# A change to a kernel

A Trainium2 kernel in Tile. Each change is traced through the code before it is run; then its result is given, and at the end why.

## The inputs

From the reference program:

~~~python
D_MODEL = 1024
BATCH = 1
SEQ = 4096
DEPTH = 1
A_DK = 128
A_DV = 128
A_HEADS = D_MODEL // (2 * A_DV)
CONV_K = 4
B_DK = 128
B_DV = 128
B_HEADS = D_MODEL // (2 * B_DV)
ROPE_BASE = 10000.0
CHUNK = 64
N_GROUPS = 8
EXPERTS_PER_GROUP = 8
N_EXPERTS = N_GROUPS * EXPERTS_PER_GROUP
TOP_K = 2
D_EXPERT = 256
EPS = 1e-6
A_QK = A_HEADS * A_DK
A_V = A_HEADS * A_DV
A_CONV = 2 * A_QK + A_V
B_QK = B_HEADS * B_DK
B_V = B_HEADS * B_DV
D_MIX = A_V + B_V
IN_SIZES = (A_QK, A_QK, A_V, A_V, A_HEADS, A_HEADS, B_QK, B_QK, B_V, B_V)
D_IN = sum(IN_SIZES)
kernel_name = "hybrid_deltanet_retention_hmoe"
_drawn_inputs = setup_inputs
def setup_inputs(seed: int = 0) -> dict:
    key = jax.random.key(seed)
    ks = jax.random.split(key, 20)
    f32 = jnp.float32
    def nrm(k, shape, scale):
        return jax.random.normal(k, shape, f32) * scale
    def gain(k, shape):
        return 1.0 + 0.02 * jax.random.normal(k, shape, f32)
    x = nrm(ks[0], (BATCH, SEQ, D_MODEL), 1.0)
    attn_norm = gain(ks[1], (DEPTH, D_MODEL))
    w_in = nrm(ks[2], (DEPTH, D_MODEL, D_IN), D_MODEL ** -0.5)
    conv_a = nrm(ks[3], (DEPTH, CONV_K, A_CONV), CONV_K ** -0.5)
    a_log = jnp.log(jax.random.uniform(ks[4], (DEPTH, A_HEADS), f32, 1.0, 16.0))
    dt = jnp.exp(jax.random.uniform(ks[5], (DEPTH, A_HEADS), f32, math.log(1e-3), math.log(1e-1)))
    dt_bias = dt + jnp.log(-jnp.expm1(-dt))
    norm_a = gain(ks[6], (DEPTH, A_DV))
    norm_b = gain(ks[7], (DEPTH, B_V))
    w_out = nrm(ks[8], (DEPTH, D_MIX, D_MODEL), D_MIX ** -0.5)
    ffn_norm = gain(ks[9], (DEPTH, D_MODEL))
    w_router_group = nrm(ks[10], (DEPTH, D_MODEL, N_GROUPS), D_MODEL ** -0.5)
    w_router_expert = nrm(ks[11], (DEPTH, D_MODEL, N_EXPERTS), D_MODEL ** -0.5)
    w_gate = nrm(ks[12], (DEPTH, N_EXPERTS, D_MODEL, D_EXPERT), D_MODEL ** -0.5)
    w_up = nrm(ks[13], (DEPTH, N_EXPERTS, D_MODEL, D_EXPERT), D_MODEL ** -0.5)
    w_down = nrm(ks[14], (DEPTH, N_EXPERTS, D_EXPERT, D_MODEL), D_EXPERT ** -0.5)
    final_norm = gain(ks[15], (D_MODEL,))
    return {"x": x, "attn_norm": attn_norm, "w_in": w_in, "conv_a": conv_a,
            "a_log": a_log, "dt_bias": dt_bias, "norm_a": norm_a, "norm_b": norm_b,
            "w_out": w_out, "ffn_norm": ffn_norm, "w_router_group": w_router_group,
            "w_router_expert": w_router_expert, "w_gate": w_gate, "w_up": w_up,
            "w_down": w_down, "final_norm": final_norm}
def setup_inputs(seed=0):
    import zlib
    import numpy as np
    out = dict(_drawn_inputs(seed))
    spreads = {}
    factors = {'norm_a': 14.963, 'norm_b': 15.061, 'final_norm': 8.196, 'ffn_norm': 5.98}
    for name, (base, spread) in spreads.items():
        noise = np.random.default_rng([zlib.crc32(name.encode()), seed]).standard_normal(out[name].shape)
        drawn = base * np.exp(spread * noise) if base else spread * noise
        out[name] = jnp.asarray(drawn.astype(out[name].dtype))
    for name, factor in factors.items():
        out[name] = (out[name] * factor).astype(out[name].dtype)
    return out
~~~

## The kernel

This version passes the check below. Parts that the changes do not touch are left out, as marked.

~~~python
import math
from contextlib import ExitStack
import numpy as np
import concourse.bass as bass
import concourse.tile as tile
from concourse import mybir
F32 = mybir.dt.float32
F32R = mybir.dt.float32r
BF = mybir.dt.bfloat16
I32 = mybir.dt.int32
AF = mybir.ActivationFunctionType
OP = mybir.AluOpType
PSUM = bass.MemoryType.PSUM
DRAM = bass.MemoryType.DRAM
P = 128
D = 1024
KC = D // P
T = 512
# ... lines 19 to 24 left out
NEXP, NGRP, EPG, DE = 64, 8, 8, 256
LEVELS = (1, 2, 4, 8, 16, 32, 64)
C_ID, C_UT, C_ONE, C_NEG = 0, 128, 256, 384
# ... lines 28 to 31 left out
C_N = C_CB + 512
def constants(S):
    i = np.arange(P)
    J, I = np.meshgrid(i, i, indexing="ij")
# ... lines 36 to 48 left out
    pos = np.arange(S, dtype=np.float32)
# ... lines 50 to 54 left out
def rows(ap, off, pat):
    return bass.AP(tensor=ap.tensor, offset=ap.offset + off, ap=pat)
def mixer(tc, x, attn_norm, w_in, conv_a, a_log, dt_bias, norm_a, norm_b, cst, rope, mixed):
    nc = tc.nc
    S = x.shape[-2]
    DIN = w_in.shape[-1]
    with ExitStack() as ctx:
        cp = ctx.enter_context(tc.tile_pool(name="c", bufs=1))
        wp = ctx.enter_context(tc.tile_pool(name="w", bufs=2))
        xp = ctx.enter_context(tc.tile_pool(name="x", bufs=2))
        hp = ctx.enter_context(tc.tile_pool(name="h", bufs=1))
        gp = ctx.enter_context(tc.tile_pool(name="g", bufs=2))
        sp = ctx.enter_context(tc.tile_pool(name="s", bufs=2))
        pacc = ctx.enter_context(tc.tile_pool(name="pa", bufs=2, space=PSUM))
        ptr = ctx.enter_context(tc.tile_pool(name="pt", bufs=2, space=PSUM))
        psm = ctx.enter_context(tc.tile_pool(name="ps", bufs=4, space=PSUM))
        C = cp.tile([P, C_N], F32, name="cst")
        nc.sync.dma_start(C, cst)
        ident = C[:, C_ID:C_ID + P]
# ... lines 74 to 80 left out
        pp = ptr.tile([P, 512], F32, name="tr")
# ... lines 82 to 104 left out
        def load_w(c0, n):
            wh = wp.tile([P, KC, 264], F32R, name="wh")
            wl = wp.tile([P, KC, 264], F32R, name="wl")
            for k in range(KC):
                if k % 4 == 0:
                    raw = wp.tile([P, 4, 264], F32, name="wraw")
                    nc.sync.dma_start(raw[:, :, :n], rows(w_in, c0 + k * P * DIN, [[DIN, P], [P * DIN, 4], [1, n]]))
                sc = pcol[:, 48 + k:49 + k]
# ... lines 113 to 134 left out
        def silu_gate(a, nrm, n):
            th = gp.tile([P, 256], F32, name="th", bufs=1)
# ... lines 137 to 141 left out
        def norm_out(po, e, gs, t0, col):
            ss = sp.tile([P, 2], F32, name="ss", bufs=4)
            jk = sp.tile([P, P], BF, name="jk", bufs=2)
# ... lines 145 to 153 left out
        for sb in range(S // T):
            t0 = sb * T
            st = sp.tile([P, 8], F32, name="st")
# ... lines 157 to 165 left out
                    tr = ptr.tile([P, 4, P], F32, name="tr")
# ... lines 167 to 242 left out
def gdn_pair(tc, sb, pr, co, gs, qkv, vt, L):
    nc = tc.nc
    sp, gp, ptr, psm, ex, Sa = L["sp"], L["gp"], L["ptr"], L["psm"], L["ex"], L["Sa"]
    ident, neg, C, norm_out = L["ident"], L["neg"], L["C"], L["norm_out"]
    BETA, GC, NEGC, EGC, DEC, ELAST = range(6)
    t0 = sb * T
    col = lambda w, c, h: co[:, w, 4 * c + h:4 * c + h + 1]
# ... lines 250 to 254 left out
    jk = sp.tile([P, P], BF, name="jk", bufs=2)
    for i, h in enumerate(hs):
        tr = ptr.tile([P, NT, P], F32, name="tr")
# ... lines 258 to 262 left out
        tr = ptr.tile([P, NT, P], F32, name="tr")
# ... lines 264 to 276 left out
    at, qd, am = [], [], []
    for i, h in enumerate(hs):
        tr = ptr.tile([P, NT, P], F32, name="tr")
# ... lines 280 to 283 left out
        tr = ptr.tile([P, NT, P], F32, name="tr")
# ... lines 285 to 293 left out
        a_ = gp.tile([P, NT, P], F32, name="at")
# ... lines 295 to 308 left out
    X, U = [None, None], [None, None]
    idb = ident[:, None, :].to_broadcast([P, NT, P])
    for li, m in enumerate(LEVELS):
        lv = C[:, C_LV + li * P:C_LV + li * P + P][:, None, :].to_broadcast([P, NT, P])
        mts = []
        for i in range(2):
            mt = gp.tile([P, NT, P], F32, name="mt", bufs=2)
            nc.gpsimd.tensor_tensor(mt, at[i], lv, op=OP.mult)
            mts.append(mt)
        for i in range(2):
# ... lines 319 to 321 left out
                tr = ptr.tile([P, NT, P], F32, name="tr")
                for c in range(NT):
                    nc.tensor.transpose(tr[:, c], u[:, c], ident)
                xx = gp.tile([P, NT, P], F32, name="X")
# ... lines 326 to 331 left out
            ws = gp.tile([P, NT, P], F32, name="ws")
# ... lines 333 to 366 left out
def ret_pair(tc, sb, pr, L):
    nc = tc.nc
    sp, gp, ptr, psm, Sb = L["sp"], L["gp"], L["ptr"], L["psm"], L["Sb"]
    ident, utri, C, norm_out = L["ident"], L["utri"], L["C"], L["norm_out"]
# ... lines 371 to 376 left out
    for c0 in (QB, KB):
        w = load_w(c0 + 256 * pr, 256)
        for i in range(NT):
            a = proj_n(w, i, 256)[:, :256].rearrange("p (h s d) -> p h s d", h=2, s=2)
            b = sp.tile([P, 2, 2, 64], F32, name="rb")
# ... lines 382 to 384 left out
            nc.vector.tensor_tensor(o.rearrange("p h s d -> p (h s) d"), a.rearrange("p h s d -> p (h s) d"),
                                    cos[:, None, :].to_broadcast([P, 4, 64]), op=OP.mult)
            for s in range(2):
                nc.vector.tensor_tensor(b[:, :, s], a[:, :, 1 - s], sin[:, s:s + 1].to_broadcast([P, 2, 64]), op=OP.mult)
            nc.gpsimd.tensor_tensor(o.rearrange("p h s d -> p (h s d)"), o.rearrange("p h s d -> p (h s d)"),
                                    b.rearrange("p h s d -> p (h s d)"), op=OP.add)
            qk.append(o.rearrange("p h s d -> p h (s d)"))
    vs = []
    w = load_w(VB + 256 * pr, 256)
    for i in range(NT):
        a = proj_n(w, i, 256)
        v = gp.tile([P, 2, P], F32, name="rv", bufs=5)
        for j, h in enumerate(hs):
            nc.scalar.activation(v[:, j], a[:, j * P:j * P + P], AF.Copy, scale=C[:, C_CV + h:C_CV + h + 1])
        vs.append(v)
    w = load_w(GB + 256 * pr, 256)
    gs = []
    for i in range(NT):
        a = proj_n(w, i, 256)
        gs.append(silu_gate(a, nrow[:, 128 + 256 * pr:384 + 256 * pr].rearrange("p (a b) -> p a b", a=1), 1))
    for c in range(NT):
        q, k = qk[c], qk[NT + c]
        tr = ptr.tile([P, 4, P], F32, name="tr")
        for j in range(2):
            nc.tensor.transpose(tr[:, j], q[:, j], ident)
            nc.tensor.transpose(tr[:, 2 + j], k[:, j], ident)
        qkt = gp.tile([P, 4, P], F32, name="qkt")
        nc.scalar.activation(qkt, tr, AF.Copy)
# ... lines 413 to 415 left out
        am = gp.tile([P, 2, P], F32, name="ram")
        nc.vector.tensor_tensor(am, pA, utri[:, None, :].to_broadcast([P, 2, P]), op=OP.mult)
        po = psm.tile([P, 2, P], F32, name="sm")
        for j, h in enumerate(hs):
            nc.tensor.matmul(po[:, j], qkt[:, j], Sb[:, h], start=True, stop=False)
            nc.tensor.matmul(po[:, j], am[:, j], vs[c][:, j], start=False, stop=True)
        pS = psm.tile([P, 2, P], F32, name="sm")
        for j, h in enumerate(hs):
            nc.tensor.matmul(pS[:, j], k[:, j], vs[c][:, j], start=True, stop=True)
        s = Sb[:, hs[0]:hs[0] + 2]
        nc.vector.tensor_tensor(s, pS, s, op=OP.add)
# ... lines 427 to 439 stand in the diff
    c = np.zeros((P, C2_N), np.float32)
    c[:64, C2_LT:C2_LT + 64] = i[None, :64] < i[:64, None]
    c[:, C2_I64:C2_I64 + 64] = i[None, :64]
    c[:, C2_TH:C2_TH + 32] = 128.0 * i[None, :32]
    c[:, C2_REV:C2_REV + 8] = 8.0 - i[None, :8]
    c[:, C2_P] = i
# ... lines 446 to 453 stand in the diff
        self.hi, self.lo = hi, lo
def mm3(nc, out, pairs):
    n = len(pairs)
    for i, (a, b) in enumerate(pairs):
        nc.tensor.matmul(out, a.hi, b.hi, start=(i == 0), stop=False)
        nc.tensor.matmul(out, a.hi, b.lo, start=False, stop=False)
        nc.tensor.matmul(out, a.lo, b.hi, start=False, stop=(i == n - 1))
def post(tc, x, mixed, w_out, ffn_norm, wrg, wre, cst2, x1, tab, perm, info, out):
    nc = tc.nc
    S = x.shape[-2]
    with ExitStack() as ctx:
        cp = ctx.enter_context(tc.tile_pool(name="c1", bufs=1))
        wp = ctx.enter_context(tc.tile_pool(name="w1", bufs=2))
        ap = ctx.enter_context(tc.tile_pool(name="a1", bufs=2))
        sp = ctx.enter_context(tc.tile_pool(name="s1", bufs=2))
        pacc = ctx.enter_context(tc.tile_pool(name="pa1", bufs=3, space=PSUM))
        ptr = ctx.enter_context(tc.tile_pool(name="pt1", bufs=3, space=PSUM))
        psm = ctx.enter_context(tc.tile_pool(name="ps1", bufs=2, space=PSUM))
        C = cp.tile([P, C2_N], F32, name="cst2")
        nc.sync.dma_start(C, cst2)
        ident = C[:, C2_ID:C2_ID + P]
        usb = cp.tile([P, P], BF, name="usb")
        nc.vector.tensor_copy(usb, C[:, C2_US:C2_US + P])
        oneb = cp.tile([P, P], BF, name="oneb")
        nc.vector.tensor_copy(oneb, C[:, C2_ONE:C2_ONE + P])
        ex = cp.tile([P, 8], F32, name="ex")
        nc.gpsimd.memset(ex, -0.5)
        zt = cp.tile([P, 512], F32, name="zt")
        nc.gpsimd.memset(zt, 0.0)
        n = NEXP * (S + P) * 8 // (P * 512)
        nc.sync.dma_start(bass.AP(tensor=tab.tensor, offset=tab.offset, ap=[[n * 512, P], [512, n], [1, 512]]),
                                  zt[:, None, :].to_broadcast([P, n, 512]))
        n = S * D // (P * 512)
        nc.sync.dma_start(bass.AP(tensor=out.tensor, offset=out.offset, ap=[[n * 512, P], [512, n], [1, 512]]),
                          zt[:, None, :].to_broadcast([P, n, 512]))
        prow = cp.tile([8, P], F32, name="prow1")
        nc.sync.dma_start(prow, rows(ffn_norm, 0, [[P, 8], [1, P]]))
        pc = cp.tile([P, 8], F32, name="pcol1")
        pp = ptr.tile([P, 4, P], F32, name="tr")
        nc.tensor.transpose(pp[:, 0, :8], prow, ident[:8, :8])
        nc.vector.tensor_copy(pc, pp[:, 0, :8])
        wrr = cp.tile([P, KC, 72], F32, name="wrr")
        nc.sync.dma_start(wrr[:, :, 0:8], rows(wrg, 0, [[8, P], [P * 8, KC], [1, 8]]))
        nc.sync.dma_start(wrr[:, :, 8:72], rows(wre, 0, [[64, P], [P * 64, KC], [1, 64]]))
        wr = Split(cp.tile([P, KC, 72], F32R, name="wrh"), cp.tile([P, KC, 72], F32R, name="wrl"))
        for k in range(KC):
            nc.vector.tensor_scalar(wrr[:, k], wrr[:, k], pc[:, k:k + 1], None, op0=OP.mult)
        nc.scalar.activation(wr.hi, wrr, AF.Copy)
        nc.vector.tensor_tensor(wr.lo, wrr, wr.hi.bitcast(F32), op=OP.subtract)
        wo = Split(cp.tile([P, KC, D], F32R, name="woh"), cp.tile([P, KC, D], F32R, name="wol"))
        for k in range(KC):
            raw = wp.tile([P, D], F32, name="wraw1", bufs=3)
# ... lines 506 to 515 left out
                tr = ptr.tile([P, 4, P], F32, name="tr")
# ... lines 517 to 522 left out
        for sb in range(S // T):
            t0 = sb * T
            rst = sp.tile([P, 8], F32, name="rst")
            xT = Split(ap.tile([P, KC, T], F32R, name="xh", bufs=1), ap.tile([P, KC, T], F32R, name="xl", bufs=1))
# ... lines 527 to 549 left out
            tr = ptr.tile([P, 4, P], F32, name="tr")
            for i in range(NT):
                nc.tensor.transpose(tr[:, i, :72], lt[:, i * P:i * P + P], ident[:72, :72])
            L = sp.tile([P, NT, 72], F32, name="L")
# ... lines 554 to 556 left out
            def t4(n=None):
                cnt[0] += 1
                return sp.tile([P, NT] if n is None else [P, NT, n], F32, name=f"r{cnt[0]}")
# ... lines 560 to 577 left out
            gl = L[:, :, 0:8]
            gmx, gk, goh = first_max(gl)
# ... lines 580 to 604 left out
            for oh in (oh1, oh2):
                o = sp.tile([P, NT, 8, 8], BF, name=f"OH{len(OH)}")
                nc.vector.tensor_tensor(o, goh[:, :, :, None].to_broadcast([P, NT, 8, 8]),
                                        oh[:, :, None, :].to_broadcast([P, NT, 8, 8]), op=OP.mult)
                OH.append(o.rearrange("p t g e -> p t (g e)"))
            ob = sp.tile([P, NT, 64], BF, name="ob")
# ... lines 611 to 617 left out
            pos = [t4(), t4()]
            for o, q in zip(OH, pos):
                tm = t4(64)
                nc.vector.tensor_tensor(tm, pf, o, op=OP.mult)
                nc.vector.tensor_reduce(q, tm, axis=AX, op=OP.add)
            osum = sp.tile([P, 64], F32, name="osum")
            nc.vector.tensor_reduce(osum, ob.rearrange("p t e -> p e t"), axis=AX, op=OP.add)
            nc.vector.tensor_add(oaf, oaf, osum)
            nc.vector.tensor_copy(oacc, oaf)
            R = sp.tile([P, 2, NT, 8], F32, name="R")
            nc.gpsimd.iota(R[:, 0, :, 0], pattern=[[P, NT]], base=t0, channel_multiplier=1,
                           allow_small_or_imprecise_dtypes=True)
            nc.gpsimd.iota(R[:, 1, :, 0], pattern=[[P, NT]], base=t0, channel_multiplier=1,
                           allow_small_or_imprecise_dtypes=True)
            nc.gpsimd.memset(R[:, :, :, 5:6], 1.0)
            nc.gpsimd.memset(R[:, :, :, 6:8], 0.0)
            di = sp.tile([P, 2, NT], I32, name="di")
            for j in range(2):
                nc.vector.tensor_copy(R[:, j, :, 1], E[1 - j])
                nc.vector.tensor_copy(R[:, j, :, 2], pos[1 - j])
                nc.vector.tensor_copy(R[:, j, :, 3], (w1, w2)[j])
                nc.vector.tensor_copy(R[:, j, :, 4], rst[:, 4:8])
                nc.vector.scalar_tensor_tensor(di[:, j], E[j], float(S + P), pos[j], op0=OP.mult, op1=OP.add)
            for j in range(2):
                for i in range(NT):
                    st = nc.gpsimd.indirect_dma_start(
                        out=tab, out_offset=bass.IndirectOffsetOnAxis(ap=di[:, j, i:i + 1], axis=0),
                        in_=R[:, j, i], in_offset=None)
                    for o in scat:
                        tc.declare_no_dep(st.ins, o.ins, reason="rows of other slots")
                    scat.append(st)
        cn = psm.tile([P, NT, 64], F32, name="pf")
        nc.tensor.matmul(cn[:, 0], oneb, oacc, start=True, stop=True)
        nc.tensor.matmul(cn[:64, 1, 0:2], oacc, oneb[:, 0:2], start=True, stop=True)
        cr = sp.tile([P, 64], F32, name="cr")
        nc.vector.tensor_copy(cr, cn[:, 0])
        q = sp.tile([64, 16], F32, name="q")
# ... lines 655 to 666 stand in the diff
        nc.vector.scalar_tensor_tensor(jk, oh, 1.0, C[:64, C2_CAP:C2_CAP + 64], op0=OP.mult, op1=OP.mult,
                                       accum_out=cc(4))
        nc.vector.scalar_tensor_tensor(cc(11), cc(4), 1.0 / 1024, cc(3), op0=OP.mult, op1=OP.add)
        pr = psm.tile([P, NT, 64], F32, name="pf")
        nc.tensor.matmul(pr[:, 0], C[:64, C2_P:C2_P + 1].to_broadcast([64, P]), oh, start=True, stop=True)
        nc.tensor.matmul(pr[:, 1], cc(11).to_broadcast([64, P]), ident[:64, :64], start=True, stop=True)
        pi = sp.tile([1, 64], I32, name="pi")
        nc.vector.tensor_copy(pi, pr[:1, 0])
        nc.sync.dma_start(perm, pi)
        rk = sp.tile([P, 64], F32, name="rk")
        nc.vector.tensor_copy(rk, pr[:, 1])
        nc.sync.dma_start(info[:, 0:64], rk)
        nc.vector.tensor_tensor(cc(5), cc(0), cc(4), op=OP.subtract)
        nc.vector.scalar_tensor_tensor(jk[:, :32], C[:64, C2_TH:C2_TH + 32], cc(5), C[:64, C2_ONE:C2_ONE + 32],
                                       op0=OP.is_lt, op1=OP.mult, accum_out=cc(6))
        pm = psm.tile([P, NT, 64], F32, name="pf")
        nc.tensor.matmul(pm[:64, 0, 0:2], C[:64, C2_US:C2_US + 64], cc(6).to_broadcast([64, 2]), start=True, stop=True)
        nc.tensor.matmul(pm[:, 0, 2:4], C[:64, C2_ONE:C2_ONE + P], cc(6).to_broadcast([64, 2]), start=True, stop=True)
        nc.vector.tensor_copy(cc(7), pm[:64, 0, 0:1])
        nc.vector.tensor_add(cc(8), cc(7), cc(6))
        io = sp.tile([64, 3, NOV], F32, name="io")
        nc.gpsimd.iota(io[:, 0], pattern=[[1, NOV]], base=0, channel_multiplier=0, allow_small_or_imprecise_dtypes=True)
        nc.vector.tensor_scalar(io[:, 1], io[:, 0], cc(7), None, op0=OP.is_ge)
        nc.vector.scalar_tensor_tensor(io[:, 1], io[:, 0], cc(8), io[:, 1], op0=OP.is_lt, op1=OP.mult)
        nc.vector.tensor_scalar(io[:, 2], io[:, 0], 128.0, cc(4), op0=OP.mult, op1=OP.add)
        nc.vector.tensor_scalar(cc(9), cc(7), 128.0, None, op0=OP.mult)
        nc.vector.tensor_scalar(io[:, 2], io[:, 2], cc(9), None, op0=OP.subtract)
        nc.vector.tensor_mul(io[:, 2], io[:, 2], io[:, 1])
        po = psm.tile([P, NT, 64], F32, name="pf")
        pof = po.rearrange("p a b -> p (a b)")
        nc.tensor.matmul(pof[:, 0:NOV], C[:64, C2_P:C2_P + 1].to_broadcast([64, P]), io[:, 1], start=True, stop=True)
        nc.tensor.matmul(pof[:, NOV:2 * NOV], C[:64, C2_ONE:C2_ONE + P], io[:, 2], start=True, stop=True)
        ov = sp.tile([P, 2 * NOV + 1], F32, name="ov")
        nc.vector.tensor_copy(ov[:, :2 * NOV], pof)
        nc.vector.tensor_copy(ov[:, 2 * NOV:], pm[:, 0, 2:3])
        nc.sync.dma_start(info[:, 64:64 + 2 * NOV + 1], ov)
def moe(tc, ffn_norm, w_gate, w_up, w_down, final_norm, cst2, x1, tab, perm, info, out):
    nc = tc.nc
    S = out.shape[-2]
# ... lines 706 to 720 stand in the diff
        nc.sync.dma_start(inf, info)
        C = cp.tile([P, C2_N], F32, name="cst2m")
        nc.sync.dma_start(C, cst2)
        ident = C[:, C2_ID:C2_ID + P]
        i64 = C[:, C2_I64:C2_I64 + 64]
        prow = cp.tile([8, P], F32, name="prow2")
        nc.sync.dma_start(prow, rows(ffn_norm, 0, [[P, 8], [1, P]]))
        pc = cp.tile([P, 8], F32, name="pcol2")
        pp = ptr.tile([P, 4, P], F32, name="tr")
        nc.tensor.transpose(pp[:, 0, :8], prow, ident[:8, :8])
        nc.vector.tensor_copy(pc, pp[:, 0, :8])
        fn = cp.tile([P, D], F32, name="fn")
        nc.sync.dma_start(fn, rows(final_norm, 0, [[0, P], [1, D]]))
        nc.vector.tensor_scalar(fn, fn, -1.0, None, op0=OP.add)
        ex = cp.tile([P, 1], F32, name="ex2")
        nc.gpsimd.memset(ex, -0.5)
# ... lines 737 to 777 stand in the diff
            v = lambda i: f[:, i, :n]
            w = lambda i: M[:, :, i]
            lk = sp.tile([P, 12, 64], F32, name="lk", bufs=1)[:, :n]
            nc.vector.tensor_tensor(lk, i64[:, None, :].to_broadcast([P, n, 64]),
                                    w(1)[:, :, None].to_broadcast([P, n, 64]), op=OP.is_equal)
            nc.vector.tensor_tensor(lk, lk, rk[:, None, :].to_broadcast([P, n, 64]), op=OP.mult)
            nc.vector.tensor_reduce(v(0), lk, axis=mybir.AxisListType.X, op=OP.add)
            nc.vector.tensor_copy(ix[:, 2, :n], v(0))
            nc.vector.tensor_copy(v(5), ix[:, 2, :n])
            nc.vector.tensor_tensor(v(0), v(0), v(5), op=OP.subtract)
            nc.vector.scalar_tensor_tensor(v(1), v(0), 1024.0, w(2), op0=OP.mult, op1=OP.is_le)
            if loop:
                nc.vector.tensor_scalar(v(2), w(1), 100.0, 1000.0, op0=OP.mult, op1=OP.add)
                nc.vector.tensor_mul(v(1), v(1), v(2))
            else:
                nc.vector.tensor_scalar(v(1), v(1), 1000.0, None, op0=OP.mult)
            nc.vector.tensor_add(v(0), v(5), v(1))
            sec = v(SEC)
            nc.vector.tensor_tensor(sec, v(0), selfkey, op=OP.is_lt)
            nc.vector.tensor_mul(sec, sec, w(5))
            for j, m in ((0, w(5)), (1, sec)):
                nc.vector.scalar_tensor_tensor(v(5), m, -BIG, w(0), op0=OP.mult, op1=OP.add)
                nc.vector.tensor_scalar(ix[:, j, :n], v(5), BIG, None, op0=OP.add)
            nc.vector.tensor_scalar(v(HR), w(4), 0.5, None, op0=OP.mult)
            nc.vector.tensor_tensor(v(CW), v(HR), w(4), op=OP.mult)
            nc.vector.tensor_mul(v(CW), v(CW), w(3))
            return f, ix
        done = []
# ... lines 806 to 814 stand in the diff
                return bass.IndirectOffsetOnAxis(ap=self.ix[:self.R, i, self.n:self.n + 1], axis=0)
# ... lines 816 to 831 stand in the diff
                a, th = self.a, ap.tile([P, DE], F32, name="th2")
                nc.scalar.activation(th, a[:, :DE], AF.Tanh, scale=self.col(HR))
# ... lines 834 to 872 stand in the diff
        def table(i0):
# ... lines 874 to 932 stand in the diff
            o = nc.sync.value_load(ovi[0:1, bass.ds(j + NOV, 1)], min_val=0, max_val=S - 1)
            M = sp.tile([P, 12, 8], F32, name="M")
            nc.sync.dma_start(M[:, 0], tab[bass.ds(e * TS + o, P), :])
            sk = sp.tile([P, 2], F32, name="sk")
            nc.sync.dma_start(sk[:, 0:1], info[:, bass.ds(j + 64, 1)])
# ... lines 938 to 952 stand in the diff
    with tc.tile_pool(name="dr", bufs=1, space=DRAM) as dp:
        mixed = mixed_in if mixed_in is not None else dp.tile([S, D], F32, name="mixed")
        x1 = dp.tile([S, D], F32, name="x1")
        tab = dp.tile([NEXP * (S + P), 8], F32, name="tab")
        perm = dp.tile([1, 64], I32, name="perm")
        info = dp.tile([P, 64 + 2 * NOV + 1], F32, name="info")
        if parts & 1:
            mixer(tc, x, attn_norm, w_in, conv_a, a_log, dt_bias, norm_a, norm_b, cst, rope, mixed)
        if parts & 2:
            post(tc, x, mixed, w_out, ffn_norm, wrg, wre, cst2, x1, tab, perm, info, out)
        if parts & 4:
            moe(tc, ffn_norm, w_gate, w_up, w_down, final_norm, cst2, x1, tab, perm, info, out)
_INS = ["x", "attn_norm", "w_in", "conv_a", "a_log", "dt_bias", "norm_a", "norm_b", "w_out", "ffn_norm",
        "w_router_group", "w_router_expert", "w_gate", "w_up", "w_down", "final_norm"]
def kernel(**inputs):
    import concourse.bacc as bacc
    from concourse.bass_utils import run_bass_kernel_spmd
    arrays = {n: np.ascontiguousarray(inputs[n]) for n in _INS}
    S = arrays["x"].shape[1]
    arrays["cst"], arrays["rope"] = constants(S)
# ... lines 973 to 977 left out
    out = nc.dram_tensor("out_0_dram", (1, S, D), F32, kind="ExternalOutput").ap()
# ... lines 979 to 982 left out
~~~

## The check

Each version is built for the chip and then run in the instruction-level simulator with its race detector on. The run must end, and the outputs must be finite and agree with the reference within bounds. A version can fail by a data race, a semaphore race, a deadlock, NaN or inf, wrong values, a read of memory that it has not written, or a refusal by the build. The simulator fills memory that was never written with NaN and refuses most reads of bytes that still belong to an earlier tile. Tile gives a tile its slot at its first write; tiles of one tag take their slots in the order in which the code first writes them, while other ready work may be reordered; a deadlock over slots is found when the kernel is built. The race detector takes semaphore waits and drains, with what follows from them, as order. Queue order serves between TensorE's matmuls and transposes, except in the row-tile case below; on another engine it does not order a compute instruction's write after an earlier compute instruction's read, whatever the distance. It also counts as data races, when nothing orders them, two engines on one PSUM bank and 32-partition quadrant, reads included; two matmuls from different row tiles of one tiling mode into one bank and quadrant; and two Pool instructions in which different Q7 cores both read or both write the same 16 partitions, the cores being counted from each operand's start partition. A wait on an engine's compute instruction covers its earlier compute instructions. Most reads of SBUF or PSUM bytes last written under another tensor's name are refused, padding included.

## Change 1, to the kernel above

~~~diff
--- before.py
+++ after.py
@@ -427,13 +427,15 @@
         cb = C[:, C_CB + hs[0] * P:C_CB + hs[0] * P + 256].rearrange("p (a b) -> p a b", a=2)
         nc.gpsimd.tensor_tensor(s, s, cb, op=OP.mult)
         norm_out(po, C[:, C_EF + hs[0]:C_EF + hs[0] + 2], gs[c], t0 + c * P, 512 + 256 * pr)
-C2_LT, C2_I64, C2_TH, C2_REV, C2_P, C2_US, C2_ONE, C2_ID, C2_KEY, C2_CAP, C2_N = (
-    0, 64, 128, 160, 168, 169, 297, 425, 553, 649, 713)
-SHALF = 32
+C2_LT, C2_I64, C2_TH, C2_REV, C2_P, C2_US, C2_ONE, C2_ID, C2_KEY, C2_CAP, C2_G, C2_GL, C2_GG, C2_N = (
+    0, 64, 128, 160, 168, 169, 297, 425, 553, 649, 713, 721, 729, 793)
 NOV = 128
-CAPS = ([256] * 2 + [224] * 2 + [208] * 2 + [192] * 5 + [176] * 3 + [160] * 8 + [144] * 10
-        + [128] * 13 + [112] * 10 + [96] * 6 + [80] * 3)
-ORDER = [r for p in zip(range(SHALF), range(SHALF, NEXP)) for r in p]
+HALF = NEXP // 2
+CAPS = [256, 224, 224, 208, 192, 192, 176, 176, 176, 160, 160, 160, 144, 144, 144, 144,
+        128, 128, 128, 128, 128, 128, 128, 128, 112, 112, 112, 112, 112, 112, 96, 80]
+NDBL = sum(c > P for c in CAPS)
+ORDER = ([r for k in range(NDBL) for r in (k, NDBL + k)] + [r for k in range(NDBL) for r in (NDBL + k, k)])
+assert 2 * NDBL == HALF
 def constants2():
     i = np.arange(P)
     J, I = np.meshgrid(i, i, indexing="ij")
@@ -446,8 +448,12 @@
     c[:, C2_US:C2_US + P] = I > J
     c[:, C2_ONE:C2_ONE + P] = 1.0
     c[:, C2_ID:C2_ID + P] = I == J
-    c[:, C2_KEY:C2_KEY + 96] = [i for i, r in enumerate(ORDER) for _ in range(2 if r < SHALF else 1)]
+    c[:, C2_KEY:C2_KEY + 96] = [i for i, r in enumerate(ORDER) for _ in range(2 if r < NDBL else 1)]
     c[:, C2_CAP:C2_CAP + 64] = [CAPS[r] for r in ORDER]
+    g = np.arange(8)
+    c[:, C2_G:C2_G + 8] = i[:, None] // 8 == g
+    c[:, C2_GL:C2_GL + 8] = g < i[:, None] // 8
+    c[:, C2_GG:C2_GG + 64] = (g[None, :] < g[:, None]).ravel()
     return c
 class Split:
     def __init__(self, hi, lo):
@@ -655,12 +661,29 @@
         cc = lambda i: q[:, i:i + 1]
         nc.vector.tensor_copy(cc(0), cn[:64, 1, 0:1])
         jk = sp.tile([64, 64], F32, name="jk1")
-        nc.vector.scalar_tensor_tensor(jk, cr[:64], cc(0), C[:64, C2_ONE:C2_ONE + 64], op0=OP.is_gt, op1=OP.mult,
-                                       accum_out=cc(1))
-        nc.vector.scalar_tensor_tensor(jk, cr[:64], cc(0), C[:64, C2_LT:C2_LT + 64], op0=OP.is_equal, op1=OP.mult,
-                                       accum_out=cc(2))
-        nc.vector.tensor_add(cc(3), cc(1), cc(2))
-        nc.vector.tensor_scalar(cc(10), cc(3), SHALF - 0.5, -(NEXP - 1.0), op0=OP.is_gt, op1=OP.mult)
+        gr = sp.tile([64, 4, 8], F32, name="gr")
+        gi = sp.tile([64, 8], I32, name="gi")
+        gt, gk, gh = gr[:, 0], gr[:, 1], gr[:, 2]
+        nc.vector.tensor_reduce(gt, cr[:64].rearrange("p (g e) -> p g e", g=8), axis=mybir.AxisListType.X, op=OP.add)
+        gq = sp.tile([64, 2, 8, 8], F32, name="gq")
+        row = gt[:, None, :].to_broadcast([64, 8, 8])
+        col = gt[:, :, None].to_broadcast([64, 8, 8])
+        nc.vector.tensor_tensor(gq[:, 0], row, col, op=OP.is_gt)
+        nc.vector.tensor_tensor(gq[:, 1], row, col, op=OP.is_equal)
+        nc.vector.tensor_tensor(gq[:, 1], gq[:, 1], C[:64, C2_GG:C2_GG + 64].rearrange("p (a b) -> p a b", a=8), op=OP.mult)
+        nc.vector.tensor_tensor(gq[:, 0], gq[:, 0], gq[:, 1], op=OP.add)
+        nc.vector.tensor_reduce(gk, gq[:, 0], axis=mybir.AxisListType.X, op=OP.add)
+        nc.vector.tensor_scalar(gi, gk, 0.5, -0.25, op0=OP.mult, op1=OP.add)
+        nc.vector.tensor_copy(gh, gi)
+        nc.vector.scalar_tensor_tensor(gk, gh, -2.0, gk, op0=OP.mult, op1=OP.add)
+        nc.vector.scalar_tensor_tensor(gt, gk, 1.0, C[:64, C2_G:C2_G + 8], op0=OP.mult, op1=OP.mult, accum_out=cc(12))
+        nc.vector.scalar_tensor_tensor(jk, cr[:64], cc(0), C[:64, C2_LT:C2_LT + 64], op0=OP.is_equal, op1=OP.mult)
+        nc.vector.scalar_tensor_tensor(jk, cr[:64], cc(0), jk, op0=OP.is_gt, op1=OP.add)
+        nc.vector.scalar_tensor_tensor(jk.rearrange("p (g e) -> p g e", g=8), gk[:, :, None].to_broadcast([64, 8, 8]),
+                                       cc(12), jk.rearrange("p (g e) -> p g e", g=8), op0=OP.is_equal, op1=OP.mult,
+                                       accum_out=cc(3))
+        nc.vector.tensor_scalar(cc(10), cc(3), NDBL - 0.5, -float(NEXP), op0=OP.is_gt, op1=OP.mult)
+        nc.vector.scalar_tensor_tensor(cc(10), cc(10), HALF + 1.0, cc(12), op0=OP.add, op1=OP.mult)
         nc.vector.scalar_tensor_tensor(cc(3), cc(3), 2.0, cc(10), op0=OP.mult, op1=OP.add)
         oh = sp.tile([64, 64], F32, name="oh")
         nc.vector.tensor_scalar(oh, C[:64, C2_I64:C2_I64 + 64], cc(3), None, op0=OP.is_equal)
@@ -706,15 +729,15 @@
     TS = S + P
     orow = bass.AP(tensor=out.tensor, offset=out.offset, ap=[[D, S], [1, D]])
     BIG = 16384.0
+    NX, NRAW = 5, 4
     with ExitStack() as ctx:
         cp = ctx.enter_context(tc.tile_pool(name="c2", bufs=1))
         wp = ctx.enter_context(tc.tile_pool(name="w2", bufs=2))
         ap = ctx.enter_context(tc.tile_pool(name="a2", bufs=2))
         sp = ctx.enter_context(tc.tile_pool(name="s2", bufs=2))
         pacc = ctx.enter_context(tc.tile_pool(name="pa2", bufs=2, space=PSUM))
-        py = ctx.enter_context(tc.tile_pool(name="py2", bufs=4, space=PSUM))
-        ptr = ctx.enter_context(tc.tile_pool(name="pt2", bufs=2, space=PSUM))
-        ctx.enter_context(tc.manual_schedule(engines={mybir.EngineType.SP}))
+        py = ctx.enter_context(tc.tile_pool(name="py2", bufs=3, space=PSUM))
+        ptr = ctx.enter_context(tc.tile_pool(name="pt2", bufs=3, space=PSUM))
         pm = cp.tile([1, 64], I32, name="pm")
         nc.sync.dma_start(pm, perm)
         inf = cp.tile([P, 64 + 2 * NOV + 1], F32, name="inf")
@@ -737,41 +760,51 @@
         rk = inf[:, 0:64]
         ovi = cp.tile([1, 2 * NOV + 1], I32, name="ovi")
         nc.vector.tensor_copy(ovi, inf[:1, 64:])
-        xgs = [cp.tile([P, D], F32, name=f"xg{i}") for i in range(5)]
+        xgs = [cp.tile([P, D], F32, name=f"xg{i}") for i in range(NX)]
         for t in xgs:
             nc.gpsimd.memset(t, 0.0)
         def expert(e):
             return nc.sync.value_load(e, min_val=0, max_val=NEXP - 1)
-        def weights(e):
-            ws, steps = [], []
+        def load(e):
+            ws, thirds, reg = [None] * 3, [], [None]
             for j in range(3):
-                raw = wp.tile([P, 4, T], F32, name="raw", bufs=5)
-                if j < 2:
-                    for s, w in ((0, w_gate), (1, w_up)):
-                        src = w[0, bass.ds(e, 1), j * T:j * T + T, :].rearrange("a (k p) d -> p (a k) d", p=P)
-                        nc.sync.dma_start(raw[:, :, s * DE:s * DE + DE], src)
-                else:
-                    raw = raw.rearrange("p (a b) d -> p a (b d)", a=2)
-                    nc.sync.dma_start(raw, w_down[0, bass.ds(e, 1)].rearrange("a (k p) d -> p (a k) d", p=P))
-                shp = [P, 4, T] if j < 2 else [P, 2, D]
-                w = Split(wp.tile(shp, F32R, name="wh2", bufs=6), wp.tile(shp, F32R, name="wl2", bufs=6))
-                ws.append(w)
-                def gu(w, raw, k, sc):
-                    nc.scalar.activation(w.hi[:, k], raw[:, k], AF.Copy, scale=sc)
-                    nc.vector.scalar_tensor_tensor(w.lo[:, k], raw[:, k], sc, w.hi[:, k].bitcast(F32),
+                raw = []
+                def fetch(j=j, raw=raw):
+                    r = wp.tile([P, 4, T], F32, name="raw", bufs=NRAW)
+                    if reg[0] is None:
+                        reg[0] = e()
+                    if j < 2:
+                        for s, w in ((0, w_gate), (1, w_up)):
+                            src = w[0, bass.ds(reg[0], 1), j * T:j * T + T, :].rearrange("a (k p) d -> p (a k) d", p=P)
+                            nc.sync.dma_start(r[:, :, s * DE:s * DE + DE], src)
+                    else:
+                        r = r.rearrange("p (a b) d -> p a (b d)", a=2)
+                        nc.sync.dma_start(r, w_down[0, bass.ds(reg[0], 1)].rearrange("a (k p) d -> p (a k) d", p=P))
+                    raw.append(r)
+                def make(j):
+                    if ws[j] is None:
+                        if j < 2:
+                            ws[j] = Split(wp.tile([P, 4, T], F32R, name="wh2", bufs=5),
+                                          wp.tile([P, 4, T], F32R, name="wl2", bufs=5))
+                        else:
+                            ws[j] = Split(wp.tile([P, 2, D], F32R, name="dh2", bufs=2),
+                                          wp.tile([P, 2, D], F32R, name="dl2", bufs=2))
+                    return ws[j]
+                def gu(raw, j, k):
+                    w = make(j)
+                    sc = pc[:, 4 * j + k:4 * j + k + 1]
+                    nc.scalar.activation(w.hi[:, k], raw[0][:, k], AF.Copy, scale=sc)
+                    nc.vector.scalar_tensor_tensor(w.lo[:, k], raw[0][:, k], sc, w.hi[:, k].bitcast(F32),
                                                    op0=OP.mult, op1=OP.subtract)
-                def dn(w, raw, k):
-                    nc.scalar.activation(w.hi[:, k], raw[:, k], AF.Copy)
-                    nc.gpsimd.tensor_tensor(w.lo[:, k], raw[:, k], w.hi[:, k].bitcast(F32), op=OP.subtract)
-                if j < 2:
-                    for k in range(4):
-                        sc = pc[:, 4 * j + k:4 * j + k + 1]
-                        steps.append(lambda w=w, raw=raw, k=k, sc=sc: gu(w, raw, k, sc))
-                else:
-                    for k in range(2):
-                        steps.append(lambda w=w, raw=raw, k=k: dn(w, raw, k))
-            return ws, steps
-        SEC, IVAL, HR, CW = 1, 2, 3, 4
+                def dn(raw, j, k):
+                    w = make(j)
+                    nc.scalar.activation(w.hi[:, k], raw[0][:, k], AF.Copy)
+                    nc.gpsimd.tensor_tensor(w.lo[:, k], raw[0][:, k], w.hi[:, k].bitcast(F32), op=OP.subtract)
+                steps = [lambda g=gu if j < 2 else dn, raw=raw, j=j, k=k: g(raw, j, k)
+                         for k in range(4 if j < 2 else 2)]
+                thirds.append((fetch, steps))
+            return ws, thirds
+        SEC, HR, CW = 1, 3, 4
         def meta(M, n, selfkey, loop):
             f = sp.tile([P, 6, 12], F32, name="mf")
             ix = sp.tile([P, 3, 12], I32, name="mi")
@@ -806,9 +839,10 @@
         def free_of(ins, others, why):
             for o in others:
                 tc.declare_no_dep(ins, o, reason=why)
-        class Tile_:
+        class Rows:
             def __init__(self, ws, f, ix, n, xg, R, expert):
                 self.ws, self.f, self.ix, self.n, self.xg, self.R, self.expert = ws, f, ix, n, xg, R, expert
+                self.xT = None
             def col(self, i):
                 return self.f[:, i, self.n:self.n + 1]
             def idx(self, i):
@@ -816,16 +850,19 @@
             def gather(self):
                 nc.gpsimd.indirect_dma_start(out=self.xg[:self.R], out_offset=None, in_=x1, in_offset=self.idx(0),
                                              bounds_check=S - 1, oob_is_err=False)
+            def turn(self, q):
+                if q == 0:
+                    self.xT = Split(ap.tile([P, KC, P], F32R, name="gh"), ap.tile([P, KC, P], F32R, name="gl"))
+                xT = self.xT
+                tr = ptr.tile([P, 4, P], F32, name="tr")
+                for j in range(4):
+                    nc.tensor.transpose(tr[:, j], self.xg[:, (4 * q + j) * P:(4 * q + j + 1) * P], ident)
+                s = (slice(None), slice(4 * q, 4 * q + 4))
+                nc.scalar.activation(xT.hi[s], tr, AF.Copy)
+                nc.vector.tensor_tensor(xT.lo[s], tr, xT.hi[s].bitcast(F32), op=OP.subtract)
             def up(self):
-                xT = Split(ap.tile([P, KC, P], F32R, name="gh"), ap.tile([P, KC, P], F32R, name="gl"))
-                for q in range(2):
-                    tr = ptr.tile([P, 4, P], F32, name="tr")
-                    for j in range(4):
-                        nc.tensor.transpose(tr[:, j], self.xg[:, (4 * q + j) * P:(4 * q + j + 1) * P], ident)
-                    s = (slice(None), slice(4 * q, 4 * q + 4))
-                    nc.scalar.activation(xT.hi[s], tr, AF.Copy)
-                    nc.vector.tensor_tensor(xT.lo[s], tr, xT.hi[s].bitcast(F32), op=OP.subtract)
                 self.a = a = pacc.tile([P, T], F32, name="acc")
+                xT = self.xT
                 mm3(nc, a, [(Split(xT.hi[:, k], xT.lo[:, k]),
                              Split(self.ws[k // 4].hi[:, k % 4], self.ws[k // 4].lo[:, k % 4])) for k in range(KC)])
             def silu(self):
@@ -834,39 +871,52 @@
                 nc.vector.scalar_tensor_tensor(th, th, 1.0, a[:, :DE], op0=OP.add, op1=OP.mult)
                 nc.vector.scalar_tensor_tensor(th, a[:, DE:], self.col(CW), th, op0=OP.mult, op1=OP.mult)
                 self.th = th
-            def down(self):
+            def turn_h(self):
                 tr = ptr.tile([P, 4, P], F32, name="tr")
                 for j in range(2):
                     nc.tensor.transpose(tr[:, j], self.th[:, j * P:j * P + P], ident)
-                hT = Split(ap.tile([P, 2, P], F32R, name="hth"), ap.tile([P, 2, P], F32R, name="htl"))
+                self.hT = hT = Split(ap.tile([P, 2, P], F32R, name="hth"), ap.tile([P, 2, P], F32R, name="htl"))
                 nc.scalar.activation(hT.hi, tr[:, :2], AF.Copy)
                 nc.vector.tensor_tensor(hT.lo, tr[:, :2], hT.hi.bitcast(F32), op=OP.subtract)
-                ws = self.ws
-                gy = nc.gpsimd.indirect_dma_start(out=self.xg[:self.R], out_offset=None, in_=orow,
-                                                  in_offset=self.idx(1), bounds_check=S - 1, oob_is_err=False)
-                free_of(gy.ins, [so for e, _, so in done if e == self.expert], "an expert's tokens are distinct")
-                self.gy = gy.ins
+            def down(self):
+                w, hT = self.ws[2], self.hT
+                self.y = []
                 for h in range(2):
                     y = py.tile([P, T], F32, name="y")
                     s = slice(h * T, h * T + T)
-                    mm3(nc, y, [(Split(hT.hi[:, k], hT.lo[:, k]), Split(ws[2].hi[:, k, s], ws[2].lo[:, k, s]))
+                    mm3(nc, y, [(Split(hT.hi[:, k], hT.lo[:, k]), Split(w.hi[:, k, s], w.lo[:, k, s]))
                                 for k in range(2)])
-                    nc.vector.tensor_tensor(self.xg[:, s], y, self.xg[:, s], op=OP.add)
-            def finish(self):
-                xg = self.xg
-                ss = sp.tile([P, 2], F32, name="ss2", bufs=4)
-                g = ap.tile([P, D], F32, name="g", bufs=2)
-                nc.scalar.activation(g, xg, AF.Square, accum_out=ss[:, 0:1])
+                    self.y.append(y)
+            def gather_y(self):
+                gy = nc.gpsimd.indirect_dma_start(out=self.xg[:self.R], out_offset=None, in_=orow,
+                                                  in_offset=self.idx(1), bounds_check=S - 1, oob_is_err=False)
+                free_of(gy.ins, [so for e, _, so in done if e >= self.expert - 1],
+                        "neighbours in the order share no token")
+                self.gy = gy.ins
+            def add(self):
+                for h in range(2):
+                    s = slice(h * T, h * T + T)
+                    nc.vector.tensor_tensor(self.xg[:, s], self.y[h], self.xg[:, s], op=OP.add)
+            def square(self):
+                self.ss = sp.tile([P, 2], F32, name="ss2", bufs=4)
+                j = ap.tile([P, D], BF, name="jx2", bufs=1)
+                nc.scalar.activation(j, self.xg, AF.Square, accum_out=self.ss[:, 0:1])
+            def rms(self):
+                ss = self.ss
                 nc.vector.tensor_scalar(ss[:, 0:1], ss[:, 0:1], 1.0 / D, EPS, op0=OP.mult, op1=OP.add)
                 nc.gpsimd.tensor_tensor(ss[:, 1:2], ss[:, 0:1], ex, op=OP.pow)
+            def gain(self):
+                self.g = ap.tile([P, D], F32, name="g", bufs=1)
+                nc.scalar.activation(self.g, fn, AF.Copy, scale=self.col(SEC), bias=1.0)
+            def norm(self):
+                ss = self.ss
                 nc.vector.tensor_scalar(ss[:, 1:2], ss[:, 1:2], -1.0, self.col(SEC), op0=OP.add, op1=OP.mult)
                 nc.vector.tensor_scalar(ss[:, 1:2], ss[:, 1:2], 1.0, None, op0=OP.add)
-                g = ap.tile([P, D], F32, name="g", bufs=2)
-                nc.scalar.activation(g, fn, AF.Copy, scale=self.col(SEC), bias=1.0)
-                nc.vector.scalar_tensor_tensor(xg, xg, ss[:, 1:2], g, op0=OP.mult, op1=OP.mult)
-                so = nc.gpsimd.indirect_dma_start(out=orow, out_offset=self.idx(0), in_=xg[:self.R], in_offset=None,
-                                                  bounds_check=S - 1, oob_is_err=False)
-                free_of(so.ins, [i for _, a, b in done for i in (a, b)], "rows of other tokens, or gathered above")
+                nc.vector.scalar_tensor_tensor(self.xg, self.xg, ss[:, 1:2], self.g, op0=OP.mult, op1=OP.mult)
+            def scatter(self):
+                so = nc.gpsimd.indirect_dma_start(out=orow, out_offset=self.idx(0), in_=self.xg[:self.R],
+                                                  in_offset=None, bounds_check=S - 1, oob_is_err=False)
+                free_of(so.ins, [i for _, a, b in done for i in (a, b)], "rows of other tokens, or gathered before")
                 done.append((self.expert, self.gy, so.ins))
         G = 8
         tabe = tab.rearrange("(e s) w -> e s w", e=NEXP)
@@ -874,59 +924,116 @@
             M = sp.tile([P, 12, 8], F32, name="M")
             n = 0
             for i in range(i0, i0 + G):
-                k = 2 if ORDER[i] < SHALF else 1
+                k = 2 if ORDER[i] < NDBL else 1
                 e = expert(pm[0:1, i:i + 1])
                 src = tabe[bass.ds(e, 1), 0:k * P, :].rearrange("e (s p) w -> p (e s) w", p=P)
                 nc.sync.dma_start(M[:, n:n + k], src)
                 n += k
             key = C[:, C2_KEY + i0 * 3 // 2:C2_KEY + i0 * 3 // 2 + 12]
-            return meta(M, 12, key, False)
-        nxt = table(0)
-        ws, steps = weights(expert(pm[0:1, 0:1]))
-        tiles, sched = [], []
+            return lambda: meta(M, 12, key, False)
+        plan, last = [], []
         for i in range(NEXP):
             R = CAPS[ORDER[i]]
             while R > 0:
-                sched.append((i, min(R, P)))
+                plan.append((i, min(R, P)))
                 R -= P
-        n0, todo = 0, steps
-        def pieces(k):
-            for st in todo[:k]:
-                st()
-            del todo[:k]
-        def build(t):
-            nonlocal ws, todo, nxt, n0, per
-            i, R = sched[t]
-            if t == 0 or sched[t - 1][0] != i:
-                pieces(len(todo))
-                build.cur = ws
-                if i % G == 0:
-                    build.f, build.ix = nxt
-                    n0 = t
-                if i + 1 < NEXP:
-                    ws, todo = weights(expert(pm[0:1, i + 1:i + 2]))
-                if i % G == 2 and i + G - 2 < NEXP:
-                    nxt = table(i - 2 + G)
-                per = 10 // (4 * ((CAPS[ORDER[i]] + P - 1) // P)) + 1
-            x = Tile_(build.cur, build.f, build.ix, t - n0, xgs[t % len(xgs)], R, i)
-            x.gather()
-            tiles.append(x)
-        per = 3
-        build(0)
-        for t in range(len(sched) + 1):
-            if t < len(sched):
-                tiles[t].up()
-                pieces(per)
-            if t:
-                tiles[t - 1].silu()
-                pieces(per)
-            if t + 1 < len(sched):
-                build(t + 1)
-            if t:
-                tiles[t - 1].down()
-                pieces(per)
-                tiles[t - 1].finish()
-                pieces(per)
+            last.append(len(plan) - 1)
+        N = len(plan)
+        nst, upto = 10, []
+        for t in range(N + 1):
+            want = nst + (nst * NEXP * t) // N + min(4, t)
+            n = upto[-1] if upto else 0
+            while n < min(want, nst * NEXP):
+                e, k = divmod(n, nst)
+                if k < 8:
+                    o = 2 * e + k // 4 - 5
+                    ok = o < 0 or last[o // 2] + 1 <= t
+                else:
+                    ok = e < 2 or last[e - 2] + 3 <= t
+                if not ok:
+                    break
+                n += 1
+            upto.append(n)
+        for t, (i, _) in enumerate(plan):
+            assert upto[t] >= nst * i + 8 and upto[min(t + 2, N)] >= nst * i + nst, (t, i, upto[t])
+        with tc.manual_schedule():
+            ex_w, steps, pos, fetches, fetched = [], [], 0, [], 0
+            tb = {0: table(0)()}
+            def loads(e):
+                w, th = load(lambda: expert(pm[0:1, e:e + 1]))
+                ex_w.append(w)
+                for go, st in th:
+                    fetches.append(go)
+                    steps.extend(st[:-1] + [lambda g=st[-1]: (g(), fetch())])
+            def fetch():
+                nonlocal fetched
+                if fetched < len(fetches):
+                    fetches[fetched]()
+                    fetched += 1
+            def split(n):
+                nonlocal pos
+                n = min(n, len(steps))
+                while pos < n:
+                    steps[pos]()
+                    pos += 1
+            X = []
+            def new(t):
+                if t < N:
+                    i, R = plan[t]
+                    f, ix = tb[t // 12]
+                    X.append(Rows(ex_w[i], f, ix, t % 12, xgs[t % NX], R, i))
+                    X[t].gather()
+            for e in range(NEXP):
+                loads(e)
+            for _ in range(NRAW):
+                fetch()
+            new(0)
+            new(1)
+            split(upto[0])
+            X[0].turn(0)
+            X[0].turn(1)
+            for t in range(N + 3):
+                p, q = (X[t - 1] if 0 <= t - 1 < N else None), (X[t - 2] if 0 <= t - 2 < N else None)
+                c = X[t] if t < N else None
+                mt = None
+                if t % 12 == 5 and t + 7 < N:
+                    mt = table((t + 7) * 2 // 3)
+                if t + 2 < N:
+                    if (t + 2) % 12 == 0:
+                        tb[(t + 2) // 12] = tbn()
+                    new(t + 2)
+                if mt:
+                    tbn = mt
+                todo = upto[min(t + 1, N)] - pos
+                base = pos
+                if c:
+                    c.up()
+                if q:
+                    q.add()
+                if p:
+                    p.silu()
+                if q:
+                    q.square()
+                split(base + todo // 4)
+                if q:
+                    q.rms()
+                    q.gain()
+                split(base + todo // 2)
+                if p:
+                    p.gather_y()
+                if q:
+                    q.norm()
+                split(base + todo * 3 // 4)
+                if q:
+                    q.scatter()
+                split(base + todo)
+                if p:
+                    p.turn_h()
+                if t + 1 < N:
+                    X[t + 1].turn(0)
+                    X[t + 1].turn(1)
+                if p:
+                    p.down()
         K = nc.values_load(ovi[0:1, 2 * NOV:2 * NOV + 1], min_val=0, max_val=NOV)
         with tc.For_i(0, K, 1) as j:
             e = expert(ovi[0:1, bass.ds(j, 1)])
@@ -938,15 +1045,26 @@
             nc.vector.tensor_scalar(sk[:, 1:2], sk[:, 0:1], 100.0, 1000.0, op0=OP.mult, op1=OP.add)
             f, ix = meta(M[:, :1], 1, sk[:, 1:2], True)
             done.clear()
-            ws, steps = weights(e)
-            for st in steps:
-                st()
-            x = Tile_(ws, f, ix, 0, xgs[0], P, -1)
+            ws, thirds = load(lambda: e)
+            for go, st in thirds:
+                go()
+                for s in st:
+                    s()
+            x = Rows(ws, f, ix, 0, xgs[0], P, NEXP + 2)
             x.gather()
+            x.turn(0)
+            x.turn(1)
             x.up()
             x.silu()
+            x.turn_h()
             x.down()
-            x.finish()
+            x.gather_y()
+            x.add()
+            x.square()
+            x.rms()
+            x.gain()
+            x.norm()
+            x.scatter()
 def body(tc, x, attn_norm, w_in, conv_a, a_log, dt_bias, norm_a, norm_b, w_out, ffn_norm, wrg, wre,
          w_gate, w_up, w_down, final_norm, cst, rope, cst2, out, parts=7, mixed_in=None):
     S = x.shape[-2]
~~~

### Trace

1. The hunks in order.
- Constants: `C2_G, C2_GL, C2_GG` are added and `C2_N` goes from 713 to 793. `CAPS` has 32 entries per side, and `ORDER` is rebuilt.
- `constants2`: fills the three new fields and keys doubles by `r < NDBL`.
- `post`: ranks groups through `gr`, `gi`, `gq`, then ranks experts inside a side.
- `moe` pools: `py` 4 to 3, `ptr` 2 to 3. `manual_schedule` moves and loses its engine list.
- Weights: `load` with deferred `fetch`. `raw` 5 to 4, `wh2/wl2` 6 to 5, new `dh2/dl2` with 2.
- `Tile_` becomes `Rows` with split stages. `g` goes to 1 slot, and `jx2` is new in BF16.
- Driver: `plan`, `upto` and a three-stage pipeline. The overflow loop follows the new calls.

2. Constants. Offsets are 649+64=713, +8=721, +8=729, +64=793. `CAPS` above 128 counts 1+2+1+2+3+3+4=16, and the rest count 8+6+1+1=16, so `assert 2 * NDBL == HALF` holds. Keys number 48 per half, 96 in all, which fits 553 to 649. `C2_GL` is never read.

3. Does the ranking yield a permutation that matches `ORDER`? Group totals come from `cr`, and `gq` counts groups that are greater, or equal with a lower index (`C2_GG` is b<a), so `gk` is 0..7. `gi` takes 0.5k-0.25: -0.25, 0.25, 0.75, 1.25 and so on. Rounding to nearest gives 0,0,1,1, and parity k-2·gh is 0 or 1. Truncation would give 0 at k=2. The printed lines do not settle the conversion; the -0.25 offset fits rounding, and the Trainium skill does not say. This stays a small risk.

With parity, `cc(12)` is the side and `cc(3)` a rank 0..31 in that side.
- Side 0: 2r. `ORDER[2r]` is r in both halves.
- Side 1, r<16: 2r+33, and `ORDER[33+2r]` is r.
- Side 1, r≥16: 2r-64+33, so r=16 gives 1 and `ORDER[1]`=16.
The mapping is exact. Column 12 fits `q` of 16; `cc(1)` and `cc(2)` have no later printed reader. New operands are SBUF at partition 0, and `gr[:, 3]` is neither written nor read.

4. Does each table line up? Eight positions contain four doubles and four singles in both halves, hence 12 tiles; N=96. At t=5, `(t+7)*2//3` is 8; at t=17, 16; at t=77, 56; t=89 fails `t+7<N`. `tbn` set at t=5 is consumed at t=10, before `new(12)`. `mf` and `mi` have two slots: the third table is written at t=22, while the first is last used by tile 11 at t=13. Closed.

5. Weight progress, by the asserts.
- t=0: `upto[0]`=10, which covers 8. t=2 (expert 1): 10+13+2=25 against 18. t=3: 33 against 28.
- First half, t=3m, expert 2m: want is 20m+14 against 20m+8; t=3m+2 gives 20m+27 against 20m+18. The slot condition at k=7 needs last[2m-2]+1 = 3m-1, met.
- Second half, t=48+3m+1, expert 33+2m: relative want 20m+20 against 20m+18.
- Midpoint, `dn` of expert 32: last[30]=46, so t≥49, in time for its down.
- End, `dn` of expert 63: last[61]=92, needs 95, and the limit is `upto[96]`.
The asserts hold.

6. Could program order deadlock on a slot? `split` in iteration t uses `upto[t+1]` and follows `c.up()`. For wh2/wl2, last+1≤t+1 means that the old tile's last `up` is already written. For dh2/dl2, last+2≤t, while that tile's `down` closed iteration last+1. `fetch` runs after the last step of third k and takes the slot of third k with four slots, so its readers precede it. `acc` has two slots: `up(t)` takes t-2's, whose `silu` was in iteration t-1. `y` has three: `add` for t-2 precedes `down` for t-1. `gh/gl`, `hth/htl`, `th2` and `g` have earlier last readers, and `jx2` is only written, each time in `square`. All slot waits point backward in program order.

7. PSUM: 2+3+3=8 banks, each tile 2 KiB. They fit.

8. SBUF in `moe`, bytes per partition rounded to 32.
- cp: 256+1312+3200+512+32+4096+32+1056+20480=30976.
- wp: raw 32768, wh2/wl2 81920, dh2/dl2 32768, total 147456.
- ap: gh/gl 16384, th2 2048, hth/htl 4096, g 4096, jx2 2048, total 28672.
- sp: M 768, mf 576, mi 320, lk 3072, ss2 128, sk 64, total 4928.
The sum is 212032. The Trainium skill's SBUF page gives 224 KiB less 16 KiB of descriptor scratch, about 208 KiB. It fits by about 800 bytes, assuming no other fixed allocation that large. The `post` total cannot be formed.

9. Are `gather_y` and `scatter` still ordered where rows coincide? A token's two experts share one group, through `goh` in both `OH` products, hence one side. Adjacent positions alternate side, also at 31/32, so experts i and i-1 share no token. The exemption `e >= self.expert - 1` is therefore sound. A shared token's earlier expert is at most i-2; its last tile is at least two before the first tile of i. `gather_y` of tile u comes in iteration u+1, and scatters through u-2 are already emitted, so the required edge exists.

Example: tile 5 (expert 3) exempts scatter 3 (expert 2) but needs scatter 2 (expert 1). Is scatter 2 forgotten after scatter 3? The `tab` scatters likewise exempt each other, and the later `tab` loads need all of them; that older writers must stay recorded is inferred from this, not shown. Scatter of tile u-1 follows gather of u and is not exempt from it, because `done` lacks u; that adds only a wait. Two scatters of one token are ordered through the second tile's gather, its add and its norm.

10. `xg` reuse: `new(t+2)` takes tile t-3's buffer, whose `scatter` was emitted in iteration t-1. Transposes read all 128 rows, first written by the memsets over `range(NX)`. Rows past R stay stale but written. `turn` of a tile precedes its `gather_y`, so the residual overwrite cannot alter the stationary operand. Closed.

11. Python names and the loop: `reg[0]` is set at the first `fetch` of each expert; fetches are sequential. `make` allocates once per third. In the overflow loop three fetches use four raw slots, `done` is cleared, and stages run in dependency order. `manual_schedule()` without `engines` depends on a default that the printed lines do not show.

12. Weighing: no certain fault was found. The riskiest new access is `gather_y` with the wider exemption; it is closed by the alternating `ORDER` and the side in `cc(12)`. Remaining possibilities, in the order met, are a build refusal (a margin of about 800 bytes, argument default), then wrong values if conversion truncates. The forecast is a pass.

Verdict before the run: it passes the check (chance of passing: 77 in 100).

### Result

The version passed the check.

## Why change 1 passed

A near version deadlocked:

~~~text
DeadlockException: Deadlock detected!
Tile dh2_32289 (needed by I-32291, InstActivation from kernel.py::801) is waiting for a slot of tag 'dh2' (without tag= or offset=, a tile's tag is its name) of pool 'w2' (bufs=2); all of that tag's slots are held by dh2_32030, dh2_32165.
Tile raw_32301 (needed by I-32311, InstDMACopy from kernel.py::779) is waiting for a slot of tag 'raw' (without tag= or offset=, a tile's tag is its name) of pool 'w2' (bufs=4); all of that tag's slots are held by raw_32163, raw_32171, raw_32196, raw_32287.
If the tiles on a line above must be live at the same time, raise bufs= for their tag or give some of them another tag.
[cut]
~~~

From that version to this one:

~~~diff
--- before.py
+++ after.py
@@ -950,5 +950,5 @@
                     ok = o < 0 or last[o // 2] + 1 <= t
                 else:
-                    ok = e < 2 or last[e - 2] + 2 <= t
+                    ok = e < 2 or last[e - 2] + 3 <= t
                 if not ok:
                     break
@@ -956,5 +956,5 @@
             upto.append(n)
         for t, (i, _) in enumerate(plan):
-            assert upto[t] >= nst * i + 8 and (t + 1 > N or upto[t + 1] >= nst * i + nst), (t, i, upto[t])
+            assert upto[t] >= nst * i + 8 and upto[min(t + 2, N)] >= nst * i + nst, (t, i, upto[t])
         with tc.manual_schedule():
             ex_w, steps, pos, fetches, fetched = [], [], 0, [], 0
~~~

The place most likely to break is the two-slot tag `dh2`/`dl2`. `split` in iteration t works up to `upto[min(t + 1, N)]`, while the `down` of tile t-1, the reader that frees an old slot, closes the same iteration.

With `last[e - 2] + 2 <= t`, `upto[3]` is 10+20+3 = 33. It admits expert 2's down-weight steps, 28 and 29, because `last[0]` is 1. Iteration 2 then writes a third `dh2` before `X[1].down()`, the last reader of expert 0's slot. Under `tc.manual_schedule()` that order likely stands, so the wait can never end.

The message fits: `dh2_32289`, needed by an Activation, finds both slots held. That this is expert 2's tile is likely, since ids name no expert. The waiting `raw_32301` is likely a consequence: raw buffers drain only as the steps advance.

With `+ 3`, those steps enter at `upto[4]` and run in iteration 3, after `X[1].down()` closed iteration 2. In general an admitted step runs no earlier than last+2, one iteration after the final `down` of expert e-2.

The deciding rule comes from the code's order plus the message's slot report: under `tc.manual_schedule()`, a tile's slot must be freed by accesses, reads or writes, that do not stand behind, or depend on work that stands behind, its own first write on that write's engine.

On a chip. No chip run of this version is shown, and a pass in the simulator leaves that open.

The trace in hindsight. Step 6 decided it: "last+2≤t, while that tile's `down` closed iteration last+1" is exactly what the differing line secures. One figure in step 5 is false: at t=3, 33 is only `want`; `last[0] + 3 <= t` fails there, so `upto[3]` stops at 28 and the assert holds with no margin, 28 against 28. The counts in steps 7 and 8 recompute: 8 banks, 212032 bytes with about 800 spare. Step 3 left the integer conversion open and step 11 the default of `manual_schedule()`; the pass settles both for the build and simulator only. Step 9 rested partly on an inference about the builder, that older writers "must stay recorded", drawn from the `tab` scatters; the run shows no race there.

To carry over. When weight preparation is paced by a step table under a fixed schedule, check for each tag that the admitted write falls after the emitted last reader of the slot it reuses, counting the offset between the table index and the iteration.
